# A change to a kernel

A Trainium2 kernel in raw Bass. Each change is traced through the code before it is run; then its result is given, and at the end why.

## The inputs

From the reference program:

~~~python
D_MODEL = 2048
BATCH = 1
SEQ = 1024
DEPTH = 1
CHUNK = 64
EPS = 1e-6
S5_WIDTH = D_MODEL // 2
S5_GROUP = 16
S5_GROUPS = S5_WIDTH // S5_GROUP
S5_STATE = 64
S5_DT_MIN = 1e-3
S5_DT_MAX = 1e-1
RET_HEADS = 8
RET_WIDTH = D_MODEL // 2
RET_V_HEAD = RET_WIDTH // RET_HEADS
RET_QK_HEAD = RET_V_HEAD // 2
RET_QK = RET_HEADS * RET_QK_HEAD
ROPE_BASE = 10000.0
COL_SIZES = (S5_WIDTH, S5_WIDTH, RET_QK, RET_QK, RET_WIDTH, RET_WIDTH, D_MODEL, D_MODEL)
IN_COLS = 2 * S5_WIDTH + 2 * RET_QK + 2 * RET_WIDTH + 2 * D_MODEL
SPLIT_IDX = (S5_WIDTH,
             2 * S5_WIDTH,
             2 * S5_WIDTH + RET_QK,
             2 * S5_WIDTH + 2 * RET_QK,
             2 * S5_WIDTH + 2 * RET_QK + RET_WIDTH,
             2 * S5_WIDTH + 2 * RET_QK + 2 * RET_WIDTH,
             2 * S5_WIDTH + 2 * RET_QK + 2 * RET_WIDTH + D_MODEL)
kernel_name = "hybrid_s5_retention_gated_block"
_drawn_inputs = setup_inputs
def setup_inputs(seed: int = 0) -> dict:
    key = jax.random.key(seed)
    ks = jax.random.split(key, 20)
    f32 = jnp.float32
    nrm = lambda k, s: jax.random.normal(k, s, f32)
    x = nrm(ks[0], (BATCH, SEQ, D_MODEL))
    norm_pre = 1.0 + 0.01 * nrm(ks[1], (DEPTH, D_MODEL))
    w_in = nrm(ks[2], (DEPTH, D_MODEL, IN_COLS)) * D_MODEL ** -0.5
    lam_re = -0.5 + 0.01 * nrm(ks[3], (DEPTH, S5_GROUPS, S5_STATE))
    lam_im = (math.pi * jnp.arange(S5_STATE, dtype=f32))[None, None, :] + 0.01 * nrm(ks[4], (DEPTH, S5_GROUPS, S5_STATE))
    log_step = jax.random.uniform(ks[5], (DEPTH, S5_GROUPS), f32, math.log(S5_DT_MIN), math.log(S5_DT_MAX))
    s5_b_re = nrm(ks[6], (DEPTH, S5_GROUPS, S5_STATE, S5_GROUP)) * (2 * S5_GROUP) ** -0.5
    s5_b_im = nrm(ks[7], (DEPTH, S5_GROUPS, S5_STATE, S5_GROUP)) * (2 * S5_GROUP) ** -0.5
    s5_c_re = nrm(ks[8], (DEPTH, S5_GROUPS, S5_GROUP, S5_STATE)) * (2 * S5_STATE) ** -0.5
    s5_c_im = nrm(ks[9], (DEPTH, S5_GROUPS, S5_GROUP, S5_STATE)) * (2 * S5_STATE) ** -0.5
    s5_d = nrm(ks[10], (DEPTH, S5_WIDTH))
    w_glu = nrm(ks[11], (DEPTH, S5_WIDTH, S5_WIDTH)) * S5_WIDTH ** -0.5
    b_glu = 0.01 * nrm(ks[12], (DEPTH, S5_WIDTH))
    w_proj_s5 = nrm(ks[13], (DEPTH, S5_WIDTH, D_MODEL)) * S5_WIDTH ** -0.5
    w_proj_ret = nrm(ks[14], (DEPTH, RET_WIDTH, D_MODEL)) * RET_WIDTH ** -0.5
    w_out = nrm(ks[15], (DEPTH, D_MODEL, D_MODEL)) * D_MODEL ** -0.5
    norm_post = 1.0 + 0.01 * nrm(ks[16], (DEPTH, D_MODEL))
    return {"x": x, "norm_pre": norm_pre, "w_in": w_in, "lam_re": lam_re, "lam_im": lam_im,
            "log_step": log_step, "s5_b_re": s5_b_re, "s5_b_im": s5_b_im, "s5_c_re": s5_c_re,
            "s5_c_im": s5_c_im, "s5_d": s5_d, "w_glu": w_glu, "b_glu": b_glu,
            "w_proj_s5": w_proj_s5, "w_proj_ret": w_proj_ret, "w_out": w_out, "norm_post": norm_post}
def setup_inputs(seed=0):
    import zlib
    import numpy as np
    out = dict(_drawn_inputs(seed))
    spreads = {}
    factors = {'norm_pre': 10.707,
     'lam_re': 64.0,
     'lam_im': 17.397,
     'log_step': 18.164,
     's5_b_re': 34.561,
     's5_b_im': 33.483,
     's5_c_re': 34.828,
     's5_c_im': 35.524,
     'b_glu': 28.37,
     'norm_post': 46.858}
    for name, (base, spread) in spreads.items():
        noise = np.random.default_rng([zlib.crc32(name.encode()), seed]).standard_normal(out[name].shape)
        drawn = base * np.exp(spread * noise) if base else spread * noise
        out[name] = __import__('jax').numpy.asarray(drawn.astype(out[name].dtype))
    for name, factor in factors.items():
        out[name] = (out[name] * factor).astype(out[name].dtype)
    return out
~~~

## The kernel

This version passes the check below. Parts that the changes do not touch are left out, as marked.

~~~python
import math
from contextlib import ExitStack
import numpy as np
import concourse.bass as bass
from concourse import mybir
F32 = mybir.dt.float32
F32R = mybir.dt.float32r
I32 = mybir.dt.int32
ALU = mybir.AluOpType
ACT = mybir.ActivationFunctionType
AX_X = mybir.AxisListType.X
P = 128
D_MODEL = 2048
SEQ = 1024
CHUNK = 64
EPS = 1e-6
S5_WIDTH = D_MODEL // 2
# ... lines 18 to 21 left out
QK_HEAD = V_HEAD // 2
ROPE_BASE = 10000.0
HALF = SEQ // 2
COLS = 512
# ... lines 26 to 30 left out
A11, S1, S2, S4, S3, A12, A22 = range(7)
NAMES = ("u", "v", "zr", "zs", "gs0", "qk", "gs1", "glu", "gr0", "gr1",
         "ws0", "ws1", "wr0", "wr1", "out0", "out1")
TILES = (8, 8, 8, 8, 8, 8, 8, 4, 8, 8, 4, 4, 4, 4, 8, 8)
# ... lines 35 to 38 left out
GU, GV, GZR, GZS, GGS0, GQK, GGS1, GGLU, GGR0, GGR1, GWS0, GWS1, GWR0, GWR1, GO0, GO1 = range(16)
# ... lines 40 to 51 left out
HALF_OF = (0, 1, 0, 1)
COL_OF = (0, 1, 1, 0)
# ... lines 54 to 64 left out
def ops_of(g):
    if g < GGLU or g in (GGR0, GGR1):
# ... lines 67 to 73 stand in the diff
        return 8 * order + k + 1
    if p == S1:
# ... lines 76 to 102 left out
def build_program(nc, x, xT, wstream, gain_in, gain_out, b_glu, lam_re, lam_im, log_step,
                  b_ri, b_ir, c_ri, c_ir, d_rep, signs, eye, ones, dmat, zeta, xi,
                  gdec, rope, aops, spill, vrows, turned, m1d, m1p, m2d, m3d, out):
    with ExitStack() as ctx:
        def sb(name, shape, dt=F32):
            return ctx.enter_context(nc.sbuf_tensor(name, shape, dt))
        def sem(name):
            return ctx.enter_context(nc.semaphore(name))
        bx = sb("bx", [P, 8, COLS])
        by = sb("by", [P, 8, COLS])
# ... lines 113 to 120 left out
        eye_sb = sb("eye_sb", [P, P])
        ones_sb = sb("ones_sb", [P, P])
        gain_sb = sb("gain_sb", [P, 16])
        bglu_sb = sb("bglu_sb", [P, 8])
        gdec_sb = sb("gdec_sb", [P, 4])
        eps_sb = sb("eps_sb", [P, 1])
# ... lines 127 to 135 left out
        x_sum = sb("x_sum", [P, 8])
        x_rstd = sb("x_rstd", [P, 2, 4])
        psum = ctx.enter_context(nc.psum_tensor("psum", [P, 8, COLS], F32))
        def area(a, n):
            return work[:, a:a + n]
        h_t = area(0, 16384).rearrange("p (i k n) -> p i k n", i=2, k=16)
# ... lines 142 to 198 left out
        gain_row = area(16384, 2048)
        x_ring = area(18432, 4096).rearrange("p (s n) -> p s n", s=2)
# ... lines 201 to 213 stand in the diff
        power_step = sem("power_step")
        s_kept = [sem(f"s_kept{n}") for n in range(2)]
        std_ready, rstd_ready = sem("std_ready"), sem("rstd_ready")
        h_ready, s_ready = sem("h_ready"), sem("s_ready")
        op_stored = {p: sem(f"op_stored{p}") for p in (A11, S4, S3, A12, A22)}
# ... lines 219 to 224 left out
        act_evac, dve_evac, half_evac = sem("act_evac"), sem("dve_evac"), sem("half_evac")
# ... lines 226 to 238 left out
        state_in_act, state_in_dve = sem("state_in_act"), sem("state_in_dve")
        scan_done = sem("scan_done")
# ... lines 241 to 247 stand in the diff
        gz_ready, ys_ready, ys_summed, ys_stored = sem("gz_ready"), sem("ys_ready"), sem("ys_summed"), sem("ys_stored")
        qkv_loaded = sem("qkv_loaded")
# ... lines 250 to 260 left out
        gain_row_loaded = sem("gain_row_loaded")
# ... lines 262 to 268 left out
        def half_row(n):
            return slice(D_MODEL // 2 * n, D_MODEL // 2 * (n + 1))
# ... lines 271 to 278 left out
        def left(s):
# ... lines 280 to 282 left out
            whole = m_t if g == GO0 else h_t
# ... lines 284 to 287 left out
            if p == A22:
# ... lines 289 to 297 left out
        def main_banks(g):
            a = 4 * (g % 2)
            return psum[:, a:a + 4, :]
        def side_banks(g):
            a = 4 - 4 * (g % 2)
            return psum[:, a:a + 4, :]
# ... lines 304 to 333 left out
        def _(sp):
            def weights(g, row, col, k):
                n = TILES[g]
                return wstream[UNIT[g] + 2 * n * col + n * row + k]
            def load_x(q):
                i, first = q // 4, 4 * (q % 4)
                if q == 0:
                    for k in range(4):
                        sp.dma_start(h_t[:, 0, k, :], xT[k]).then_inc(bx_loaded[k], 16)
                        load_b11(GU, k)
                    return
                sp.dma_start(h_t[:, i, first:first + 4, :], xT[16 * i + first:16 * i + first + 4].rearrange("k p m -> p k m")
                             ).then_inc(x_loaded[q], 16)
            def load_b11(g, k):
                if g:
                    last = TILES[g - 1] - 1
                    sp.wait_ge(split, 2 * (step_of(g - 1, 6, min(k, last)) + 1))
                sp.dma_start(bx[:, k, :], weights(g, 0, 0, k)).then_inc(bx_loaded[k], 16)
            def load_b12(g, k):
                if g:
                    last = TILES[g - 1] - 1
                    sp.wait_ge(split, 2 * (step_of(g - 1, 4, min(k, last)) + 1))
                sp.dma_start(by[:, k, :], weights(g, 0, 1, k)).then_inc(by_loaded[k], 16)
            def load_b22(g, k):
                if g == GU:
                    sp.wait_ge(split, 2 * (step_of(g, 5, k) + 1))
                else:
                    last = TILES[g - 1] - 1
                    sp.wait_ge(split, 2 * (step_of(g - 1, 6, min(k, last)) + 1))
# ... lines 363 to 373 left out
            def store_ops(g, p):
                for n in range(2):
                    ks = slice(4 * n, 4 * n + 4)
                    whole = m_t if g == GO0 else h_t
# ... lines 378 to 384 stand in the diff
                    else:
                        src = whole[:, 1, ks, :]
# ... lines 387 to 398 left out
            def load_a(s):
# ... lines 400 to 405 left out
                if g == GGLU and p in (A11, A12, A22):
                    i, j = (1, 4 + k) if p == A22 else (0, 4 + k if p == A12 else k)
# ... lines 408 to 448 left out
            def load_qk(n):
                part, a, par, two = n // 16, n // 4 % 4, n // 2 % 2, n % 2
                dst = k_t if part else q_t
                row = 32 * (2 * (a % 2) + par)
                src = spill[4, :, 4 * part + 2 * two + a // 2, row:row + 32, :].rearrange("i p m -> p i m")
# ... lines 454 to 462 left out
            load_x(0)
            load_x(1)
            for k in range(4, 8):
# ... lines 466 to 473 stand in the diff
                for k in range(4 * half, 4 * half + 4):
                    sp.dma_start(bz[:, k, :], weights(GU, 1, 0, k)).then_inc(bz_loaded[k], 16)
                load_row(2 * half)
# ... lines 477 to 485 stand in the diff
                at = s - BASE[g]
                if g == GU:
                    if at == 24:
                        store_ops(g, S1)
                    if at == 25:
                        store_ops(g, A22)
# ... lines 492 to 501 left out
                elif g == GO0:
# ... lines 503 to 506 left out
                    if at == 20:
                        store_ops(g, A22)
# ... lines 509 to 570 left out
                if g == GGS1 and at == 6:
                    sp.wait_ge(y_full, 8)
                    for n in range(4):
                        sp.wait_ge(g_stored[n], 3 * 16)
# ... lines 575 to 642 left out
        def _(pool):
            for dst, src in ((ones_sb[:, :], ones), (sign_sb[:, :], signs), (d_sb, d_rep), (eye_sb[:, :], eye),
                             (bglu_sb[:, :], b_glu), (gdec_sb[:, :], gdec)):
                pool.dma_start(dst, src).then_inc(consts_loaded, 16)
# ... lines 647 to 776 left out
            for n, (i, c, op) in enumerate(((0, 1, A12), (1, 1, A22), (0, 0, A11))):
# ... lines 778 to 792 left out
            for n in range(BLOCKS):
                pool.wait_ge(z_scaled, 2 * n + 2)
                i, first = n // 4, BLOCK * (n % 4)
                for c in range(2):
                    at = A21_RET if (i, c) == (1, 0) else OP_BASE[GWR0] + 4 * ((A11, A12), (A11, A22))[i][c]
# ... lines 798 to 807 left out
            for n, row in enumerate((2, 2)):
                pool.wait_ge(row_scaled, n + 1)
                pool.dma_start(out[row][:, half_row(n % 2)], o_row[:, row, half_row(n % 2)], accum_op=ALU.add
# ... lines 811 to 813 left out
        def _(act):
            A = nc.scalar
            act.dma_start(gain_sb[:, :], gain_in).then_inc(gain_loaded, 16)
            for dst, src in ((lam_r, lam_re), (lam_i, lam_im), (step_sb, log_step)):
# ... lines 818 to 830 stand in the diff
            def give_back():
                act.wait_ge(first_scaled, 1)
                A.activation(token_as_step(product_banks(GU, 2)), by_step(kept(3)), ACT.Copy).then_inc(std_ready, 1)
            def give_back_last():
                act.wait_ge(dve_evac, dve_count(GO1, 3))
                A.activation(side_banks(GO1), kept_4(0), ACT.Copy).then_inc(std_ready, 1)
            act.wait_ge(setup_step, 1)
            A.activation(rstd[1][:, 0:1], eps_sb[:, 0:1], ACT.Sqrt)
            act.wait_ge(gain_loaded, 16)
            def heads(s):
# ... lines 841 to 843 left out
                if g == GU:
                    if p in (A11, A12):
                        at = k if p == A11 else 8 + k
                        gain = gain_sb[:, at:at + 1]
                        if at < 4:
                            act.wait_ge(bx_loaded[at], 2 * 16)
# ... lines 850 to 856 stand in the diff
                    if p in (A11, A12, A22):
                        act.wait_ge(gated, {A11: 11, A12: 15, A22: 16}[p])
# ... lines 859 to 864 left out
                A.activation(a_hi[:, r, :], left(s), ACT.Copy, scale=gain).then_inc(head, 1)
# ... lines 866 to 872 left out
                    act.wait_ge(summed, sums_before(g, p, k) + 1)
                A.activation(b_hi[:, r, :], right(s), ACT.Copy).then_inc(head, 1)
            def free(b, g):
                if g == GU:
                    if b < 3:
                        act.wait_ge(squared, 5 + b)
                    return
                if g == GQK and b == 3:
                    act.wait_ge(rotated, 3)
                if g == GGS1 and b < 2:
                    act.wait_ge(g_stored[2 - 2 * b], 3 * 16)
                    act.wait_ge(g_stored[3 - 2 * b], 3 * 16)
# ... lines 885 to 904 left out
            def take_first():
                act.wait_ge(step_done, step_of(GU, 0, TILES[GU] - 1) + 1)
                for n in range(4):
                    A.activation(by_step(kept(3))[:, n], token_as_step(product_banks(GU, 0))[:, n], ACT.Copy).then_inc(raw_taken, 1)
            def evacuate(g, p):
# ... lines 910 to 913 left out
                func = ACT.Copy
                if p == 6:
                    func = {GZR: ACT.Silu, GZS: ACT.Silu, GGS0: ACT.Sigmoid, GGS1: ACT.Sigmoid,
                            GGR0: ACT.Sigmoid, GGR1: ACT.Sigmoid}.get(g, ACT.Copy)
                if p == 6 and g == GGLU:
                    for n in range(4):
                        done = A.activation(kept_4(b)[:, n, :], banks[:, n, :], ACT.Sigmoid, bias=bglu_sb[:, n:n + 1])
                    done.then_inc(act_evac, 1)
                elif p == 6 and g in HALVES:
                    A.activation(kept_4(b)[:, 0:2], banks[:, 0:2], func).then_inc(half_evac, 1)
                    A.activation(kept_4(b)[:, 2:4], banks[:, 2:4], func).then_inc(act_evac, 1)
                else:
                    A.activation(kept_view(g, b), bank_view(g, banks), func).then_inc(act_evac, 1)
            def shape(g, p):
# ... lines 928 to 933 left out
                if g == GGLU:
                    for n in range(4):
                        m = 4 * COL_OF[b] + n
                        done = A.activation(kept_4(b)[:, n, :], kept_4(b)[:, n, :], func, bias=bglu_sb[:, m:m + 1])
                    done.then_inc(shaped, 1)
                else:
                    A.activation(kept(b), kept(b), func).then_inc(shaped, 1)
            def shaped_until(g, p):
                return 3 * sum(i in (GZR, GZS, GGS0, GGS1, GGLU, GGR0, GGR1) for i in range(g)) + p - 2
            def store(g, p, parts=range(4)):
# ... lines 944 to 946 left out
                elif p == 6 and g != GU:
                    act.wait_ge(act_evac, 4 * g + 4)
# ... lines 949 to 962 left out
            def squares(g, p, first=0, blocks=4):
# ... lines 964 to 968 left out
                elif p == 6:
                    act.wait_ge(act_evac, 4 * g + 4)
                else:
                    act.wait_ge(dve_evac, dve_count(g, p))
                for n in range(first, first + blocks):
# ... lines 974 to 982 left out
                    A.activation(m_junk, block_n, ACT.Square,
                                 accum_out=ssq[:, 4 * HALF_OF[b] + n, 2 * (g - GO0) + COL_OF[b]:2 * (g - GO0) + COL_OF[b] + 1]
                                 ).then_inc(out_squared, 1)
            m_junk = ret_state[:, :, :].rearrange("p a n -> p (a n)")
            def root_rows(i):
                act.wait_ge(rows_normed, 2 * i + 1)
                A.activation(rstd_out[:, ROWS_OF[i]], rstd_out[:, ROWS_OF[i]], ACT.Sqrt, scale=1.0 / D_MODEL,
                             bias=eps_sb[:, 0:1]).then_inc(out_std, 1)
# ... lines 991 to 1012 left out
            def turn_m1(n):
# ... lines 1014 to 1016 left out
                A.activation(m1_turned[:, n % 2, :].rearrange("p (g t h) -> p g t h", g=8, t=STEP),
                             mat_ring[:, n % 2, :].rearrange("p (t h g) -> p g t h", t=STEP, g=8), ACT.Copy
# ... lines 1019 to 1021 left out
            def shift(j):
# ... lines 1023 to 1027 left out
                for par in range(2 if j < 2 else 1):
                    src = state[64 * par:64 * par + 64, 0:CHUNKS, 1, 4 * j:4 * j + 4].rearrange("p c k -> p k c")
                    A.activation(sc_ring[64:128, j % 2, par::2, :], src, ACT.Copy).then_inc(shifted_act, 1)
            def take_y():
                act.wait_ge(kept_stored[1], store_until(GQK, 1))
                for j in range(8):
# ... lines 1034 to 1038 left out
                    if j >= 4:
                        act.wait_ge(g_stored[j % 4], 2 * 16)
                    bank = 2 * (j % 4)
                    A.activation(g_step[j % 4].rearrange("p (b n) -> p b n", b=2), psum[:, bank:bank + 2, :],
                                 ACT.Gelu_apprx_tanh).then_inc(gelu_done, 1)
                    act.wait_ge(gelu_done, j + 1)
                    act.dma_start(turned[8 + j].rearrange("(p n) -> p n", p=P), g_step[j % 4]).then_inc(g_stored[j % 4], 16)
            def retain():
                act.wait_ge(kept_stored[1], store_until(GGR0, 1))
                act.wait_ge(kept_stored[2], store_until(GGR0, 2))
                for n in range(BLOCKS):
                    o_n = o_t[n % 2]
                    for par in range(2):
# ... lines 1052 to 1054 left out
                        A.activation(o_n[:, par], psum[:, 4 + par, :].rearrange("p (a n) -> p a n", a=4), ACT.Copy
                                     ).then_inc(o_copied, 1)
                    for hd in range(HEADS):
                        act.wait_ge(o_copied, 2 * n + hd // 4 + 1)
                        A.activation(o_junk[:, 8 * (n % 2) + hd, :], o_n[:, hd // 4, hd % 4, :], ACT.Square,
                                     accum_out=o_sum[:, n % 2, hd:hd + 1]).then_inc(o_squared, 1)
# ... lines 1061 to 1064 left out
                    A.activation(o_rstd[:, n % 2, :], o_sum[:, n % 2, :], ACT.Sqrt, scale=1.0 / V_HEAD, bias=eps_sb[:, 0:1]
                                 ).then_inc(ostd_ready, 1)
                    act.wait_ge(o_inverse, n + 1)
                    for a in range(4):
                        last = A.activation(o_n[:, 0, a, :], o_n[:, 0, a, :], ACT.Copy, scale=o_rstd[:, n % 2, a:a + 1])
                    last.then_inc(o_scaled_act, 1)
            def finish_last():
                act.wait_ge(rows_normed, 6)
                A.activation(ones_sb[:, :], eye_sb[:, :], ACT.Copy, scale=rstd_out[:, 7:8]).then_inc(row_scaled, 1)
                for half in range(2):
# ... lines 1075 to 1081 stand in the diff
                    evacuate(*over)
                if over == (GV, 6):
                    take_m2(range(16))
                if s < STEPS:
                    heads(s)
                if over == (GV, 6):
# ... lines 1088 to 1101 stand in the diff
                if over and over[1] in ((1, 2, 4) if over[0] == GU else (0, 1, 2, 6)) and over != (GO1, 6) and over not in EARLY:
                    evacuate(*over)
                if over == (GZR, 6):
# ... lines 1105 to 1135 left out
                if s == BASE[GO1] + 36:
                    A.activation(x_rstd[:, 0, 0:1], eps_sb[:, 0:1], ACT.Sqrt)
# ... lines 1138 to 1150 left out
        def _(dve):
# ... lines 1152 to 1221 left out
            def m3_part(n):
# ... lines 1223 to 1239 left out
                    tt(m3_tmp, coefs(cc_q), pows(pow_im), ALU.mult)
                else:
# ... lines 1242 to 1260 stand in the diff
                norm = rstd_step.unsqueeze(1).broadcast_to([P, 4, STEP, HC])
                dve.wait_ge(std_ready, 5)
                if b:
                    dve.wait_ge(raw_taken, 4)
                    V.tensor_tensor(by_step(kept(b)), by_step(kept(b)), norm, ALU.mult).then_inc(first_scaled, 1)
                else:
                    dve.wait_ge(act_evac, 1)
                    V.tensor_tensor(by_step(kept(b)), by_step(kept(b)), norm, ALU.mult).then_inc(dve_evac, 1)
# ... lines 1269 to 1288 left out
            def rests(s):
# ... lines 1290 to 1292 left out
                if g == GU and p in (A11, A12):
                    at = k if p == A11 else 8 + k
                    V.scalar_tensor_tensor(a_lo[:, r, :], left(s), gain_sb[:, at:at + 1], a_hi[:, r, :].bitcast(F32),
# ... lines 1296 to 1300 left out
            def evacuate(g, p):
                dve.wait_ge(step_done, step_of(g, p, TILES[g] - 1) + 1)
                b = KEEP[p]
                dve.wait_ge(act_evac, 4 * g + (4 if g == GU and p == 4 else {3: 3, 4: 2, 5: 1, 6: 4}[p]))
                banks = product_banks(g, p)
                V.tensor_tensor(kept_view(g, b), bank_view(g, banks), kept_view(g, b), ALU.add).then_inc(dve_evac, 1)
            def sum_h(p, k):
# ... lines 1308 to 1315 stand in the diff
                    dve.wait_ge(h_ready, h_order(0, k) + 1)
                    V.tensor_tensor(s_buf[:, k, :], s_buf[:, k, :], a11, ALU.subtract).then_inc(s_ready, 1)
                elif p == S4:
                    dve.wait_ge(s_kept[k // 4], 32)
                    dve.wait_ge(h_ready, h_order(0, 8 + k) + 1)
# ... lines 1321 to 1341 left out
            def place_eye(r):
                V.tensor_copy(turner[:, r, :, 0:P], eye_sb[:, :].unsqueeze(1).broadcast_to([P, 8, P])).then_inc(turner_ready, 1)
# ... lines 1344 to 1353 left out
            def take_states():
                for j in range(8):
                    dve.wait_ge(step_in_full, 2 * j + 2)
                    V.tensor_copy(states_of(j, 1), psum[:, state_bank(2 * j + 1), :].rearrange("p (k c) -> p k c", k=4)
# ... lines 1358 to 1417 left out
            def rotate(p, part):
# ... lines 1419 to 1423 left out
                if part == 0:
                    if p == 6:
                        dve.wait_ge(rope_loaded, 48)
                        dve.wait_ge(act_evac, 4 * GQK + 4)
# ... lines 1428 to 1447 left out
            def finish_glu(p):
# ... lines 1449 to 1453 left out
                if p == 6:
                    dve.wait_ge(act_evac, 4 * GGLU + 4)
# ... lines 1456 to 1458 left out
            def decay_scores(n):
                for par in range(2):
# ... lines 1461 to 1463 left out
                    V.tensor_tensor(s_dec[:, par, :], psum[:, 6 + par, :], dmat_sb[:, par, :], ALU.mult).then_inc(scores_decayed, 1)
# ... lines 1465 to 1469 left out
            def scale_k(n):
# ... lines 1471 to 1473 left out
                V.tensor_tensor(k_zeta, psum[:, 0 if n else 4, :], zeta_sb, ALU.mult).then_inc(k_zeta_ready, 1)
            def next_state(n):
# ... lines 1476 to 1479 left out
                for a in range(4):
                    V.scalar_tensor_tensor(ret_state[:, a, :], ret_state[:, a, :], gdec_sb[:, a:a + 1],
                                           psum[:, 1, 128 * a:128 * a + 128], ALU.mult, ALU.add).then_inc(state_ready, 1)
            def scale_o(n):
                dve.wait_ge(ostd_ready, n + 1)
                V.reciprocal(o_rstd[:, n % 2, :], o_rstd[:, n % 2, :]).then_inc(o_inverse, 1)
# ... lines 1486 to 1516 left out
            def gate_product(n):
# ... lines 1518 to 1520 left out
                if p == 6:
                    dve.wait_ge(act_evac, 4 * g + 4)
# ... lines 1523 to 1534 left out
            def take_rows(g, p):
# ... lines 1536 to 1540 left out
                elif p == 6:
                    dve.wait_ge(act_evac, 4 * g + 4)
                else:
                    dve.wait_ge(dve_evac, dve_count(g, p))
                if g == GO0 and p == 3:
                    dve.wait_ge(gain_row_loaded, 48)
                    for op in (A11, S4, S3, A12, A22):
# ... lines 1548 to 1564 left out
            def invert_rows(i):
                dve.wait_ge(out_std, i + 1)
                V.reciprocal(rstd_out[:, ROWS_OF[i]], rstd_out[:, ROWS_OF[i]]).then_inc(rows_normed, 1)
            def finish_row(n, half):
# ... lines 1569 to 1572 left out
                else:
                    dve.wait_ge(rows_loaded[int(n in (1, 3))], {0: 48, 1: 48, 3: 64, 4: 64, 7: 80}[n])
# ... lines 1575 to 1582 stand in the diff
                    g, p, k = place(s)
                    at = s - BASE[g]
# ... lines 1585 to 1646 left out
                if g == GO1 and 1 <= at < 5:
                    take_rows(GO0, at + 2)
# ... lines 1649 to 1659 stand in the diff
                    if at == 22:
                        scale_h(0, 0)
                    if 22 <= at < 37:
                        scale_h(0, at - 21)
                    if 22 <= at < 30:
# ... lines 1665 to 1678 left out
                if g == GV:
# ... lines 1680 to 1692 left out
                    if at == 55:
                        dve.wait_ge(consts_loaded, 6 * 16)
                        tt(lags.rearrange("p (j h g) -> p j h g", j=8, h=GROUP),
                           eye_sb[:, P - GROUP:P].unsqueeze(1).unsqueeze(3).broadcast_to([P, 8, GROUP, 8]),
# ... lines 1697 to 1749 left out
        @block.tensor
        def _(pe):
# ... lines 1752 to 1762 stand in the diff
                    pe.wait_ge(act_evac, 4)
                elif p == 0 and g:
                    pe.wait_ge(dve_evac, dve_before(g))
# ... lines 1766 to 1773 stand in the diff
                        if g == GGR1:
                            pe.wait_ge(z_scaled, 16)
                            pe.wait_ge(state_ready, 28)
                            pe.wait_ge(k_zeta_ready, 7)
                elif p in (2, 3, 4):
                    pe.wait_ge(act_evac, 4 * g + p - 1)
                elif g == GU and p == 6:
                    pe.wait_ge(dve_evac, dve_count(g, 3))
                elif (g, p) == (GO1, 5):
                    pe.wait_ge(std_ready, 7)
# ... lines 1784 to 1798 left out
            def multiply(s):
# ... lines 1800 to 1806 left out
                last = k == TILES[g] - 1
                on = p in (2, 3, 4) or p == 6 and g != GU or p == 5 and g in (GU, GO1)
                for part in range(3):
# ... lines 1810 to 1815 left out
                    for n in range(4):
# ... lines 1817 to 1820 left out
                        if g in ROWS_OUT:
                            done = T.matmul(bank, a[:, r, cols], b[:, r, :], start=first and part == 0, stop=last and part == 2,
                                            skip_group_check=on)
                        else:
                            done = T.matmul(bank, b[:, r, cols], a[:, r, :], start=first and part == 0, stop=last and part == 2,
# ... lines 1826 to 1853 left out
            def turn_windows():
                pe.wait_ge(dve_evac, dve_before(GZR))
                pe.wait_ge(window_ready, 8)
                for b in range(32):
# ... lines 1858 to 1860 left out
                    if b == 6:
                        pe.wait_ge(act_evac, 4 * GZR)
# ... lines 1863 to 1870 left out
            def step_inputs():
                pe.wait_ge(dve_evac, dve_before(GZS))
                pe.wait_ge(s5_loaded, 11 * 16)
                for b in range(16):
# ... lines 1875 to 1877 left out
                    if b == 12:
                        pe.wait_ge(act_evac, 4 * GZS)
# ... lines 1880 to 1888 left out
            def outputs():
                pe.wait_ge(dve_evac, dve_before(GGS1))
                for j in range(8):
                    if j == 2:
                        pe.wait_ge(act_evac, 4 * GGS1)
# ... lines 1894 to 1905 left out
            def scores(n):
# ... lines 1907 to 1909 left out
                for a in range(4):
                    for par in range(2):
                        rows = slice(64 * par, 64 * par + 64)
                        last = T.matmul(psum[:, 6 + par, 128 * a:128 * a + 128], k_t[rows, a, tok], q_t[rows, a, tok],
                                        start=True, stop=True)
                        if a == 3:
                            last.then_inc(scores_full, 1)
            def turn_k(n):
# ... lines 1918 to 1920 left out
                for a in range(4):
                    last = T.transpose(psum[:, 0 if n else 4, 128 * a:128 * a + 128], k_t[:, a, tok], eye_sb[:, :])
                last.then_inc(k_turned, 1)
            def turn_o(n):
# ... lines 1925 to 1928 left out
                else:
                    pe.wait_ge(act_evac, 4 * GGR1)
                for par in range(2):
                    for a in range(4):
                        last = T.transpose(psum[:, 2 + par, 128 * a:128 * a + 128], o_t[n % 2][:, par, a, :], eye_sb[:, :])
                last.then_inc(o_turned, 1)
            def retain():
                pe.wait_ge(cleared, 2)
                for n in range(BLOCKS):
# ... lines 1938 to 1942 left out
                    for par in range(2):
                        for a in range(4):
                            hd = 2 * a + par
                            last = T.matmul(psum[:, 4 + par, 128 * a:128 * a + 128], s_dec[:, par, 128 * a:128 * a + 128],
                                            v_row[:, n, V_HEAD * hd:V_HEAD * hd + V_HEAD], start=(a == 0),
                                            stop=(n == 0 and a == 3), skip_group_check=True)
                        if n == 0:
                            last.then_inc(o_full, 1)
# ... lines 1951 to 1953 left out
                    for a in range(4 if n else 0):
                        for par in range(2):
                            rows = slice(64 * par, 64 * par + 64)
                            last = T.matmul(psum[:, 4 + par, 128 * a:128 * a + 128], q_xi[rows, a, :], ret_state[rows, a, :],
                                            start=False, stop=(a == 3), skip_group_check=True)
                            if a == 3:
                                last.then_inc(o_full, 1)
                    if n + 1 < BLOCKS:
# ... lines 1962 to 1965 left out
                        for a in range(4):
                            for par in range(2):
                                hd = 2 * a + par
                                last = T.matmul(psum[64 * par:64 * par + 64, 1, 128 * a:128 * a + 128],
                                                k_zeta[:, 64 * hd:64 * hd + 64],
                                                v_row[:, n, V_HEAD * hd:V_HEAD * hd + V_HEAD], start=True, stop=True)
                        last.then_inc(kv_full, 1)
# ... lines 1973 to 1976 left out
            for s in range(STEPS):
# ... lines 1978 to 1992 left out
                if s < STEPS - 2:
                    multiply(s)
# ... lines 1995 to 2002 stand in the diff
    scale = QK_HEAD ** -0.5
    ahead = (idx[:, None] // CHUNK) > (idx[None, :] // CHUNK)
    dist = np.abs(idx[None, :] - idx[:, None])
    dmat = np.where(ahead, 0.0, np.exp(dist[None] * log_g[:, None, None])) * scale
    dmat = dmat.reshape(4, 2, BLOCK, BLOCK).transpose(2, 1, 0, 3).reshape(BLOCK, -1)
    zeta = np.exp((BLOCK - 1 - idx)[:, None] * log_g[None, :]) * scale
    zeta = np.repeat(zeta, QK_HEAD, axis=1)
    xi = np.exp((idx + 1.0)[None, :] * log_g[:, None])
    xi = np.repeat(xi.reshape(4, 2, 1, BLOCK), QK_HEAD, axis=2).transpose(1, 2, 0, 3).reshape(P, -1)
    gdec = np.repeat(np.exp(BLOCK * log_g).reshape(4, 2).T, QK_HEAD, axis=0)
    return [np.ascontiguousarray(a, dtype=np.float32) for a in (dmat, zeta, xi, gdec)]
def rope_table():
# ... lines 2015 to 2018 left out
    both = np.tile(both, (P // half, 1, 1)).reshape(P, 2, 2, HALF).transpose(2, 0, 1, 3)
    return np.ascontiguousarray(both, dtype=np.float32)
def layouts(x, norm_pre, w_in, lam_re, lam_im, log_step, s5_b_re, s5_b_im, s5_c_re, s5_c_im,
            s5_d, w_glu, b_glu, w_proj_s5, w_proj_ret, w_out, norm_post):
    def units(w):
        r, c = w.shape
        return w.reshape(r // P, P, c // COLS, COLS).transpose(2, 0, 1, 3)
    w = w_in[0]
    at = np.cumsum([0, S5_WIDTH, S5_WIDTH, 512, 512, S5_WIDTH, S5_WIDTH, D_MODEL, D_MODEL])
    part = [w[:, a:b] for a, b in zip(at[:-1], at[1:])]
    turn = (P * np.arange(8)[:, None] + np.arange(P).reshape(8, GROUP).T.reshape(1, -1)).reshape(-1)
    rot = np.arange(512).reshape(HEADS, 2, QK_HEAD // 2).transpose(1, 0, 2).reshape(-1)
# ... lines 2031 to 2036 left out
    stream = np.concatenate([r.reshape(-1, P, COLS) for r in runs], axis=0)
    def states(a):
        return np.ascontiguousarray(np.concatenate([a.T, a.T], axis=0))
    def stack(a, b):
        both = np.concatenate([a.transpose(1, 0, 2), b.transpose(1, 0, 2)], axis=0)
        return np.ascontiguousarray(both.reshape(P, -1))
    br, bi = s5_b_re[0], s5_b_im[0]
    cr, ci = s5_c_re[0].transpose(0, 2, 1), s5_c_im[0].transpose(0, 2, 1)
    d = np.tile(s5_d[0].reshape(GROUPS, GROUP).T, (STEP, 1))
    signs = np.ones((P, 2), np.float32)
    signs[64:, 0] = -1.0
    signs[:64, 1] = -1.0
    dmat, zeta, xi, gdec = retention_tables()
# ... lines 2050 to 2056 stand in the diff
        "b_glu": b_glu[0][turn].reshape(8, P).T,
        "lam_re": states(lam_re[0]),
# ... lines 2059 to 2067 left out
def kernel(**inputs):
# ... lines 2069 to 2081 left out
    args["out"] = nc.dram_tensor("out_rows", (SEQ // P, P, D_MODEL), F32, kind="ExternalOutput").ap()
    build_program(nc, **args)
    r = run_bass_kernel_spmd(nc, [{f"in_{n}": a for n, a in arrays.items()}], core_ids=[0])
    return r.results[0]["out_rows"].reshape(1, SEQ, D_MODEL)
~~~

## The check

Each version is built for the chip and then run in the instruction-level simulator with its race detector on. The run must end, and the outputs must be finite and agree with the reference within bounds. A version can fail by a data race, a semaphore race, a deadlock, NaN or inf, wrong values, a read of memory that it has not written, or a refusal by the build. The simulator fills memory that was never written with NaN and refuses most reads of bytes that still belong to an earlier tile.

## Change 1, to the kernel above

~~~diff
--- before.py
+++ after.py
@@ -67,7 +67,7 @@
         return OP_BASE[GU]
     return OP_BASE[{GGLU: GGLU, GWS0: GWS0, GWS1: GWS0, GWR0: GWR0, GWR1: GWR0, GO0: GO0, GO1: GO0}[g]]
 def h_order(i, k):
-    return 16 + k if i == 0 else 2 * (k % 8) + k // 8
+    return 8 + k if i == 0 else k
 def s_order(g, p, k):
     order = {S1: 0, S2: 1, S4: 2, S3: 3}[p]
     if g == GU:
@@ -201,13 +201,15 @@
         x_sum_rows = {0: x_ring[:, 0, :], 1: x_ring[:, 1, :], 4: by[:, 0:4, :].rearrange("p k m -> p (k m)"),
                       3: by[:, 4:8, :].rearrange("p k m -> p (k m)"), 7: keep[:, 3, :],
                       5: bz[:, 0:4, :].rearrange("p k m -> p (k m)"), 6: bz[:, 4:8, :].rearrange("p k m -> p (k m)")}
+        x_junk = area(16384, 2048)
         x_rows = [keep[:, 0, :], keep[:, 1, :], keep[:, 2, :], area(18432, 2048),
                   keep[:, 0, :], keep[:, 1, :], keep[:, 2, :], araw[:, :, :].rearrange("p r m -> p (r m)")]
         rstd = [araw[:, 0, :], area(21568, 512)]
         rstd_step = araw[:, 2, :].rearrange("p (t c) -> p t c", t=STEP)
         consts_loaded, s5_loaded, params_loaded = sem("consts_loaded"), sem("s5_loaded"), sem("params_loaded")
         gain_loaded = sem("gain_loaded")
-        x_loaded = {q: sem(f"x_loaded{q}") for q in range(1, 8)}
+        x_loaded = {q: sem(f"x_loaded{q}") for q in range(1, 4)}
+        rows_scaled, rows_turned, a22_ready = sem("rows_scaled"), sem("rows_turned"), sem("a22_ready")
         first_scaled = sem("first_scaled")
         squared, raw_taken, sums_done = sem("squared"), sem("raw_taken"), sem("sums_done")
         powers_ready = sem("powers_ready")
@@ -241,7 +243,7 @@
         shifted_act, shifted_dve = sem("shifted_act"), sem("shifted_dve")
         y_full, gelu_done = sem("y_full"), sem("gelu_done")
         g_loaded = sem("g_loaded")
-        g_stored = [x_loaded[n + 1] for n in range(4)]
+        g_stored = [x_loaded[1], x_loaded[2], x_loaded[3], gain_loaded]
         g_summed, glu_ops_stored = sem("g_summed"), sem("glu_ops_stored")
         rope_loaded = sem("rope_loaded")
         zs_loaded = [sem(f"zs_loaded{n}") for n in range(2)]
@@ -378,7 +380,9 @@
                     if p in (A11, A12, A22):
                         i, first = (1, 8) if p == A22 else (0, 8 if p == A12 else 0)
                         src = whole[:, i, first + 4 * n:first + 4 * n + 4, :]
-                        if g == GU:
+                        if g == GU and p == A22:
+                            sp.wait_ge(a22_ready, 4 * n + 4)
+                        elif g == GU:
                             sp.wait_ge(h_ready, h_order(i, first + 4 * n + 3) + 1)
                         else:
                             sp.wait_ge(gated, {A11: 11, A12: 15, A22: 16}[p])
@@ -466,8 +470,8 @@
                 load_b11(GU, k)
             def load_row(n):
                 done = (rows_loaded[0], rows_loaded[1], late_loaded, gain_row_loaded)[n % 4]
-                if n >= 4:
-                    sp.wait_ge(squared, n - 3)
+                if 4 <= n < 7:
+                    sp.wait_ge(rows_turned, 16)
                 sp.dma_start(x_rows[n], x[(n + 4) % 8]).then_inc(done, 16)
             for half in range(2):
                 load_x(2 + half)
@@ -477,9 +481,7 @@
                 load_row(2 * half + 1)
             for k in range(8):
                 load_b12(GU, k)
-            for q in (4, 6, 5, 7):
-                load_x(q)
-            for n in range(4, 8):
+            for n in (7, 4, 5, 6):
                 load_row(n)
             for s in range(STEPS):
                 g, p, k = place(s)
@@ -818,13 +820,22 @@
                 act.dma_start(dst, src).then_inc(s5_loaded, 16)
             def square_row(n):
                 act.wait_ge((rows_loaded[0], rows_loaded[1], late_loaded, gain_row_loaded)[n % 4], 16 * (n // 4 + 1))
-                A.activation(x_rows[n], x_rows[n], ACT.Square, accum_out=x_sum[:, n:n + 1]).then_inc(squared, 1)
+                if 1 <= n < 4:
+                    act.wait_ge(squared, n)
+                A.activation(x_junk if n < 4 else x_rows[n], x_rows[n], ACT.Square, accum_out=x_sum[:, n:n + 1]).then_inc(squared, 1)
+            def root_pair(n):
+                act.wait_ge(squared, 2 * n + 2)
+                A.activation(x_rstd[:, 1, 2 * n:2 * n + 2], x_sum[:, 2 * n:2 * n + 2], ACT.Sqrt, scale=1.0 / D_MODEL,
+                             bias=eps_sb[:, 0:1]).then_inc(std_ready, 1)
+            def take_turned(k):
+                act.wait_ge(rows_turned, 2 * k + 2)
+                A.activation(h_t[:, 1, 8 + k, :], psum[:, (2 * k + 1) % 4, :], ACT.Copy, scale=gain_sb[:, 8 + k:9 + k]).then_inc(a22_ready, 1)
             def root(i):
                 act.wait_ge(squared, 8 - 4 * i)
                 src = x_sum[:, 4 - 4 * i:8 - 4 * i]
                 A.activation(x_rstd[:, i, :], src, ACT.Sqrt, scale=1.0 / D_MODEL, bias=eps_sb[:, 0:1]).then_inc(std_ready, 1)
             def take_norm(i):
-                act.wait_ge(sums_done, 2 - i)
+                act.wait_ge(sums_done, 1)
                 A.activation(rstd[i], psum[:, 5 - 4 * i, :], ACT.Copy).then_inc(std_ready, 1)
                 if i == 0:
                     A.activation(rstd_step, psum[:, 5, :].rearrange("p (c t) -> p t c", t=STEP), ACT.Copy).then_inc(std_ready, 1)
@@ -850,7 +861,7 @@
                         else:
                             act.wait_ge(x_loaded[at // 4], 16)
                     elif p == A22:
-                        act.wait_ge(h_ready, h_order(1, 8 + k) + 1)
+                        act.wait_ge(a22_ready, k + 1)
                     else:
                         act.wait_ge(s_ready, s_order(g, p, k))
                 elif g == GO0:
@@ -1075,7 +1086,7 @@
                     act.wait_ge(bank_done, 6 + 2 * half)
                     A.activation(o_row[:, 7, half_row(half)].rearrange("p (n m) -> p n m", n=2),
                                  side_banks(GO1)[:, 2 * half:2 * half + 2, :], ACT.Copy).then_inc(row_scaled, 1)
-            ROW_AT = (8, 9, 11, 12, 17, 18, 19, 20)
+            ROW_AT = (6, 7, 10, 11, 17, 18, 19, 20)
             for s in range(STEPS + TAIL):
                 over = ended(s - 3)
                 if over in EARLY:
@@ -1088,14 +1099,19 @@
                     take_m2(range(16, 32))
                 if s in ROW_AT:
                     square_row(ROW_AT.index(s))
+                if s in (7, 11):
+                    root_pair(int(s == 11))
                 if s == 9:
                     take_first()
+                if 15 <= s < 19:
+                    take_turned(2 * s - 30)
+                    take_turned(2 * s - 29)
                 if s == 18:
                     evacuate(GU, 5)
-                if s in (12, 20):
-                    root(s == 12)
-                if s in (13, 21):
-                    take_norm(s == 13)
+                if s == 20:
+                    root(0)
+                if s == 21:
+                    take_norm(0)
                 if s == 22:
                     give_back()
                 over = ended(s - 3)
@@ -1242,19 +1258,25 @@
                     V.tensor_tensor(stage, stage, m3_tmp, ALU.subtract).then_inc(m3_ready, 1)
             then(V.memset(eps_sb[:, :], EPS))
             dve.wait_ge(gain_loaded, 16)
+            def scale_rows(n):
+                dve.wait_ge(std_ready, n + 1)
+                V.reciprocal(x_rstd[:, 1, 2 * n:2 * n + 2], x_rstd[:, 1, 2 * n:2 * n + 2]).then_inc(rstd_ready, 1)
+                dve.wait_ge(rstd_ready, n + 1)
+                for row in (2 * n, 2 * n + 1):
+                    V.tensor_scalar(x_rows[row], x_rows[row], x_rstd[:, 1, row:row + 1], None, ALU.mult).then_inc(rows_scaled, 1)
+            def take_turned(k):
+                dve.wait_ge(rows_turned, 2 * k + 1)
+                V.tensor_scalar(h_t[:, 1, k, :], psum[:, 2 * k % 4, :], gain_sb[:, k:k + 1], None, ALU.mult).then_inc(h_ready, 1)
             def invert(i):
                 n = 1 - i
                 dve.wait_ge(std_ready, 2 * n + 1)
                 V.reciprocal(x_rstd[:, i, :], x_rstd[:, i, :]).then_inc(rstd_ready, 1)
-                if i:
-                    dve.wait_ge(consts_loaded, 6 * 16)
+                dve.wait_ge(consts_loaded, 6 * 16)
                 dve.wait_ge(rstd_ready, 2 * n + 1)
                 V.tensor_tensor(rstd[i].rearrange("p (b n) -> p b n", b=4), eye_sb[:, :].unsqueeze(1).broadcast_to([P, 4, P]),
                                 x_rstd[:, i, :].unsqueeze(2).broadcast_to([P, 4, P]), ALU.mult).then_inc(rstd_ready, 1)
             def scale_h(i, k):
                 dve.wait_ge(std_ready, 4 - 2 * i)
-                if i:
-                    dve.wait_ge(x_loaded[4 + k // 4], 16)
                 V.scalar_tensor_tensor(h_t[:, i, k, :], h_t[:, i, k, :], gain_sb[:, k:k + 1], rstd[i],
                                        ALU.mult, ALU.mult).then_inc(h_ready, 1)
             def by_norm(b):
@@ -1308,8 +1330,9 @@
                 a11, a12, a21, a22 = h_t[:, 0, k, :], h_t[:, 0, 8 + k, :], h_t[:, 1, k, :], h_t[:, 1, 8 + k, :]
                 if p == S1:
                     if k >= 4:
-                        dve.wait_ge(squared, 4)
-                    dve.wait_ge(h_ready, h_order(1, 8 + k) + 1)
+                        dve.wait_ge(rows_turned, 16)
+                    dve.wait_ge(h_ready, h_order(1, k) + 1)
+                    dve.wait_ge(a22_ready, k + 1)
                     V.tensor_tensor(s_buf[:, k, :], a21, a22, ALU.add).then_inc(s_ready, 1)
                 elif p == S2:
                     dve.wait_ge(s_kept[k // 4], 16)
@@ -1575,8 +1598,8 @@
                 cols = half_row(half)
                 V.scalar_tensor_tensor(o_row[:, n, cols], o_row[:, n, cols], rstd_out[:, n:n + 1], x_sum_rows[n][:, cols],
                                        ALU.mult, ALU.add).then_inc(rows_ready, 1)
-            T1_AT = {11: (0, 1), 12: (2, 3, 4), 13: (5,), 14: (6,), 15: (7,)}
-            S1_AT = {13 + k: (k,) for k in range(8)}
+            T1_AT = {13: (0, 1), 14: (2, 3), 15: (4, 5), 16: (6, 7)}
+            S1_AT = {15: (0,), 16: (1, 2), 17: (3,), 18: (4,), 19: (5,), 20: (6,), 21: (7,)}
             S4_AT = {30: (0, 1), 31: (2,), 32: (3,), 33: (4,), 34: (5,), 35: (6,), 36: (7,)}
             for s in range(STEPS + TAIL):
                 if s < STEPS:
@@ -1649,11 +1672,14 @@
                 if g == GU:
                     for k in T1_AT.get(at, ()):
                         weights_summed(step_of(GU, 1, k))
-                    if at in (12, 20):
-                        invert(at == 12)
+                    if at in (8, 12):
+                        scale_rows(int(at == 12))
+                    if at == 20:
+                        invert(0)
+                    if 15 <= at < 19:
+                        take_turned(2 * at - 30)
+                        take_turned(2 * at - 29)
                     for k in S1_AT.get(at, ()):
-                        scale_h(1, k)
-                        scale_h(1, 8 + k)
                         sum_h(S1, k)
                     if at in (21, 46):
                         by_norm(3 if at == 21 else 0)
@@ -1752,11 +1778,18 @@
             T = nc.tensor
             def spread_norm(i):
                 pe.wait_ge(rstd_ready, 4 - 2 * i)
-                if i:
-                    pe.wait_ge(consts_loaded, 6 * 16)
-                else:
-                    pe.wait_ge(act_evac, 1)
+                pe.wait_ge(act_evac, 1)
                 T.matmul(psum[:, 5 - 4 * i, :], ones_sb[:, :], rstd[i], start=True, stop=True).then_inc(sums_done, 1)
+            def turn_rows(step):
+                pe.wait_ge(rows_scaled, 4)
+                pe.wait_ge(consts_loaded, 6 * 16)
+                for n in range(4 * step, 4 * step + 4):
+                    k = n // 2 + 8 * (n % 2)
+                    if n >= 4:
+                        pe.wait_ge(a22_ready if n % 2 else h_ready, n // 2 - 1)
+                    for row in range(4):
+                        last = T.transpose(psum[:, n % 4, P * row:P * row + P], x_rows[row][:, P * k:P * k + P], eye_sb[:, :])
+                    last.then_inc(rows_turned, 1)
             def banks_free(g, p):
                 if g == GV and p < 2:
                     pe.wait_ge(dve_evac, dve_count(GU, 6 if p else 4))
@@ -1766,8 +1799,11 @@
                     if g == GGR1:
                         pe.wait_ge(o_copied, 16)
                         pe.wait_ge(scores_decayed, 16)
-                elif g == GU and p in (1, 2):
-                    pe.wait_ge(std_ready, 2 if p == 1 else 6)
+                elif g == GU and p == 1:
+                    pe.wait_ge(h_ready, 8)
+                    pe.wait_ge(a22_ready, 8)
+                elif g == GU and p == 2:
+                    pe.wait_ge(std_ready, 6)
                 elif p == 1:
                     if g:
                         pe.wait_ge(act_evac, 4 * g)
@@ -1995,8 +2031,10 @@
                 elif s == STEPS - 2:
                     multiply_last()
                     add_last()
-                if s in (11, 19):
-                    spread_norm(s == 11)
+                if 12 <= s < 16:
+                    turn_rows(s - 12)
+                if s == 19:
+                    spread_norm(0)
 def retention_tables():
     log_g = np.log1p(-np.exp2(-5.0 - np.arange(HEADS)))
     idx = np.arange(BLOCK)
@@ -2050,7 +2088,7 @@
     xs = x[0]
     arrays = {
         "x": xs.reshape(8, P, D_MODEL),
-        "xT": xs.reshape(2, HALF, 16, P).transpose(0, 2, 3, 1).reshape(32, P, HALF),
+        "xT": xs[0:HALF].reshape(HALF, 16, P).transpose(1, 2, 0),
         "wstream": stream,
         "gain_in": norm_pre[0].reshape(16, P).T,
         "gain_out": np.broadcast_to(norm_post[0], (P, D_MODEL)),
~~~

### Trace

1. The hunks, in order.
 - `h_order`: the i=1 orders become k, the i=0 orders 8+k.
 - Names: `x_junk = area(16384, 2048)`; `x_loaded` shrinks to 1..3; new semaphores `rows_scaled`, `rows_turned`, `a22_ready`.
 - `g_stored` takes `gain_loaded` as its fourth member.
 - `store_ops`: GU A22 waits on `a22_ready`.
 - `load_row`: rows 4 to 6 wait `rows_turned` 16, row 7 waits on nothing; the order is 7, 4, 5, 6; x quarters 4..7 are no longer loaded.
 - ACT: squares of rows 0..3 go to `x_junk`; `root_pair` and `take_turned` are new; `take_norm` waits `sums_done` 1; the A22 heads wait on `a22_ready`.
 - ACT loop: new `ROW_AT`, with `take_turned` at s=15..18.
 - DVE: `scale_rows`, `take_turned`, changed `invert`, `scale_h`, `sum_h`, and schedule tables.
 - PE: `turn_rows` at s=12..15 in banks 0..3; `banks_free` for GU p=1.
 - Host: `xT` holds the first half only.

2. Data layout. `load_row(n)` reads `x[(n + 4) % 8]`, so rows 0..3 are x blocks 4..7, the second half of the tokens. `T.transpose(psum[:, n % 4, P * row:...], x_rows[row][:, P * k:...], eye_sb)` puts features on partitions and tokens along the columns. This matches `h_t[:, 1, k, :]` as the old `xT[16 + k]` gave it. `xs[0:HALF].reshape(HALF, 16, P).transpose(1, 2, 0)` is [16, P, HALF], and `load_x` asks only for i=0. The layout closes.

3. Counts of `std_ready` and `rstd_ready`. `root_pair` gives 1 and 2, `root(0)` 3, `take_norm(0)` 4 and 5, and `give_back` 6. `invert(0)` waits for 3, `scale_h(0, k)` for 4, `by_norm` for 5, and p=2 for 6. `scale_rows` raises `rstd_ready` to 1 and 2, `invert(0)` to 3 and 4, and `spread_norm(0)` waits for 4. These agree.

4. Does `x_junk` collide with the S1 sums? The definition of `s_buf` is left out, but the first S1 sum waits `h_ready` 1. That follows `rows_turned` 1, `rows_scaled` 4, `std_ready` 2 and `squared` 4, so all four junk writes have ended. The new `act.wait_ge(squared, n)` orders the junk writes among themselves. Closed.

5. Bank reuse in `turn_rows`. For n=0, k=0, bank 0; for n=1, k=8, bank 1; for n=4, k=2, bank 0 after `h_ready` 1, which is the copy of n=0. For n=13, bank 1 needs the ACT copy of n=9, which is `take_turned(4)`; the wait is `a22_ready >= 13 // 2 - 1 = 5`. For n=15 it is 6, after copy 5 of n=11. The waits name the right previous readers, and bank safety closes.

6. `g_stored`. The three x semaphores stand at 16 after the x loads, and `gain_loaded` at 16 after its one DMA. The waits 2*16 and 3*16 thus still mean one and two stores. Closed.

7. Semaphore of row 7. `done` is `(rows_loaded[0], rows_loaded[1], late_loaded, gain_row_loaded)[n % 4]`, so rows 3 and 7 share `gain_row_loaded`. Before the change row 7 waited `squared` 4, after row 3 had been consumed. Now `if 4 <= n < 7` skips row 7, and only `load_b12(GU, k)` stands between the two loads; its wait is under `if g:` and g is 0. Both DMAs can be in flight while `square_row(3)` waits for 16. The Trainium skill's DMA page says two DMAs in flight on one semaphore can meet such a wait before the first has fully landed. This is a genuine possible fault, though by s=11 both may have arrived.

8. Can the new waits be met in program order? Engine by engine near step 15:
 - PE at s=12 issues n=0..3, at s=13 n=4..7, at s=14 n=8..11, at s=15 n=12..15.
 - ACT runs `take_turned(2 * s - 30)` and the next: s=15 gives k=0,1; s=16 gives 2,3; s=17 gives 4,5; s=18 gives 6,7.
 - After ACT's s=16, `a22_ready` is 4. PE needs 5 at n=13 and 6 at n=15, so both need ACT's s=17 block.

9. What stands ahead of that block on ACT at s=17? The loop body reads `if s in ROW_AT: square_row(ROW_AT.index(s))`, then `root_pair`, then `take_first`, then `if 15 <= s < 19: take_turned(...)`. `ROW_AT = (6, 7, 10, 11, 17, 18, 19, 20)`, so at s=17 `square_row(4)` is issued first. It does `act.wait_ge(rows_loaded[0], 16 * (4 // 4 + 1))`, which is 32.

10. Who brings `rows_loaded[0]` to 32? Row 0 brings 16, and row 4 the next 16. Row 4's load is behind `sp.wait_ge(rows_turned, 16)`. The final-row waits in `finish_row` (48 for row 0, 64 for row 4, 80 for row 7) fit two loads at the start and no other early increment. So row 4 needs all 16 turns.

11. The cycle. ACT at s=17 waits for row 4. SP holds row 4 until `rows_turned` is 16. PE stops before n=13 with `rows_turned` at 13 at most, waiting for `a22_ready` 5. The fifth increment is `take_turned(4)` on ACT, behind the stuck wait. Is there another source of `a22_ready`? The only printed increment is in ACT's `take_turned`. Could PE pass n=13 earlier? No, since the first four copies cannot give 5. ACT's queue is in order, so `take_turned(4)` cannot pass the wait. The cycle does not depend on timing.

12. Remaining places. DVE's `take_turned` at 15..18 has the matching k values and does not break the cycle. `sum_h(S1, 4)` needs `rows_turned` 16 too and also stays stuck. The operands are legal: ACT and VectorE read PSUM fp32, and the transposes take fp32 rows and identity.

13. Two faults stand: the shared count of step 7, which depends on arrival order and on how the detector judges it, and the wait cycle of steps 9 to 11, which is met on every schedule. The semaphore fault lies earlier in the program, at s=11, and might be reported first. The certain one is the circular wait, so the forecast is a hang.

Verdict before the run: it deadlocks (chance of passing: 3 in 100).

### Result

The version failed with a semaphore race.

~~~text
SemaphoreRace: Activation (I-3006) waits for semaphore $242 gain_row_loaded >= 16, which can be met by SP (I-78) (incremented it to 16) and also by SP (I-87) (incremented it to 32): on hardware the wait may pass after either.
~~~

## Trying a fix

Step 7 found it: I-3006 is ACT's wait for 16 in `square_row(3)`, I-78 likely row 3's load, I-87 row 7's, which `if 4 <= n < 7` leaves unordered. Row 7 must follow `squared` 4. The deadlock of steps 9 to 11 also needs `take_turned` before `square_row(4)`.

~~~diff
--- before.py
+++ after.py
@@ -471,6 +471,6 @@
             def load_row(n):
                 done = (rows_loaded[0], rows_loaded[1], late_loaded, gain_row_loaded)[n % 4]
-                if 4 <= n < 7:
-                    sp.wait_ge(rows_turned, 16)
+                if n >= 4:
+                    sp.wait_ge(squared if n == 7 else rows_turned, 4 if n == 7 else 16)
                 sp.dma_start(x_rows[n], x[(n + 4) % 8]).then_inc(done, 16)
             for half in range(2):
@@ -1098,4 +1098,7 @@
                 if over == (GV, 6):
                     take_m2(range(16, 32))
+                if 15 <= s < 19:
+                    take_turned(2 * s - 30)
+                    take_turned(2 * s - 29)
                 if s in ROW_AT:
                     square_row(ROW_AT.index(s))
@@ -1104,7 +1107,4 @@
                 if s == 9:
                     take_first()
-                if 15 <= s < 19:
-                    take_turned(2 * s - 30)
-                    take_turned(2 * s - 29)
                 if s == 18:
                     evacuate(GU, 5)
~~~

`squared` 4 follows the wait in `square_row(3)`, so row 7's increment comes after it. At s=17 `a22_ready` reaches 6 before the wait for row 4, so all 16 turns can end. `square_row(4)` still precedes `evacuate(GU, 5)`. The risk is in left-out lines: PE's step 16 needs the copies of s=18, which stand behind `heads(18)`; a two-slot operand ring would hang there. Three slots look likelier. Chance of passing: 72 in 100.

The patched version passed the check.

The run confirms the two changes together: the race on `gain_row_loaded` is gone and no hang shows. The patched version was not run on a chip. The wait for `squared` 4 cures the race. It is not the only cure, so "must" above is too strict: a wait on SP for `gain_row_loaded` 16 before row 7's load would also order the later increment after the counted one. It gives up row 7's early issue, which could overlap the squares of rows 0 to 3. The moved `take_turned` block was never run alone, so its need rests on the trace. The ring depth in the forecast was a guess at left-out lines.

## Why change 1 failed

For a wait for at least a count, a later increment is safe when it is ordered after the wait, or after the increments that the wait counted. Row 7's is ordered after neither. Before the change, `sp.wait_ge(squared, n - 3)` held it until `square_row(3)` had read row 3.

The result on a chip could be wrong: the Trainium skill's DMA page says that two DMAs in flight on one semaphore can fill the count before the first has landed, and it reports stale partitions. `square_row(3)` could then read row 3 too early.

For the cycle, the rule is that an in-order engine must issue the work that another engine waits for before its own wait on a result that depends on that work.

The trace in hindsight. Step 13 went wrong, not the finding of step 7. Step 7 had the shared semaphore, the missing wait and the skill's rule, but called it "a genuine possible fault, though by s=11 both may have arrived". Arrival was beside the point: the check asks whether an order exists, and the unguarded row 7 has none on any schedule. Step 13 itself noted that the fault lies earlier, at s=11, then ranked the cycle first, although the blocking `square_row(4)` is issued only at s=17.

Steps 8 to 11 hold when recounted. No run showed the cycle by itself, since the race was reported first. The patched version does not have it: at s=17 its ACT loop issues `take_turned(4)` and `take_turned(5)` ahead of `square_row(4)`.

To carry over. When a change reorders DMAs that share a completion semaphore or drops a guard from one, check for each wait for at least a count that every later DMA which it does not count is issued only after that wait has passed, or after the increments that it counts have arrived; if neither order exists and the later increment can meet the wait in place of a counted one, expect the race whatever the arrival times, and rank it by where that wait and that DMA stand in the program.
